# A change to a kernel

A Trainium2 kernel in Tile. Each change is traced through the code before it is run; then its result is given, and at the end why.

## The inputs

From the reference program:

~~~python
D_MODEL = 1024
BATCH = 1
SEQ = 256
DEPTH = 2
MIX_WIDTH = D_MODEL
MLA_HEADS = 8
MLA_V = (MIX_WIDTH // 2) // MLA_HEADS
MLA_NOPE = 64
MLA_ROPE = 32
MLA_Q_LORA = D_MODEL // 4
MLA_KV_LORA = D_MODEL // 8
FOX_HEADS = 8
FOX_HEAD_DIM = (MIX_WIDTH // 2) // FOX_HEADS
FOX_W = FOX_HEADS * FOX_HEAD_DIM
IN_SPLITS = (MLA_Q_LORA, MLA_KV_LORA, MLA_ROPE, FOX_W, FOX_W, FOX_W, FOX_HEADS)
IN_COLS = sum(IN_SPLITS)
Q_BLOCK = 128
ROPE_THETA = 10000.0
D_FF = D_MODEL * 7 // 2
N_EXPERTS = 8
TOP_K = 2
EPS = 1e-6
DEPTH_2 = 1
HEAD_DIM = 64
RWKV_HEADS = 8
RWKV_DIM = RWKV_HEADS * HEAD_DIM
LORA_W = 64
LORA_A = 64
LORA_G = 128
RWKV_COLS = 3 * RWKV_DIM + LORA_W + LORA_A + LORA_G
ATTN_PATTERNS = ((128, 1), (512, 4), (2048, 16))
ATTN_HEADS_PER_GROUP = 4
ATTN_HEADS = ATTN_HEADS_PER_GROUP * len(ATTN_PATTERNS)
ATTN_DIM = ATTN_HEADS * HEAD_DIM
ATTN_COLS = 3 * ATTN_DIM
ATTN_OUT_DIM = ATTN_HEADS_PER_GROUP * HEAD_DIM
ROT_DIM = HEAD_DIM // 4
ROPE_THETA_2 = 500000.0
def setup_inputs(seed=0):
    out = dict(first_inputs(seed))
    for name, value in second_inputs(seed + 1).items():
        if name != "x":
            out[name + "_2"] = value
    return out
def setup_inputs(seed=0):
    import zlib
    import numpy as np
    out = dict(_drawn_inputs(seed))
    spreads = {}
    factors = {'q_norm_g': 3.171,
     'norm1_g_2': 2.999,
     'a_gate0_2': 2.722,
     'gn_w_2': 25.458,
     'gn_b_2': 22.396,
     'q_norm_g_2': 6.99,
     'k_norm_g_2': 8.0,
     'b_merge_2': 6.474,
     'b_router_group_2': 33.715,
     'b_router_expert_2': 38.968,
     'norm2_g_2': 7.449}
    for name, (base, spread) in spreads.items():
        noise = np.random.default_rng([zlib.crc32(name.encode()), seed]).standard_normal(out[name].shape)
        drawn = base * np.exp(spread * noise) if base else spread * noise
        out[name] = jnp.asarray(drawn.astype(out[name].dtype))
    for name, factor in factors.items():
        out[name] = (out[name] * factor).astype(out[name].dtype)
    return out
~~~

## The kernel

This version passes the check below. Parts that the changes do not touch are left out, as marked.

~~~python
import math
from contextlib import ExitStack
import numpy as np
import concourse.bass as bass
import concourse.tile as tile
from concourse import mybir
FT = mybir.dt.float32
FR = mybir.dt.float32r
I32 = mybir.dt.int32
AF = mybir.ActivationFunctionType
OP = mybir.AluOpType
AX = mybir.AxisListType
# ... lines 13 to 130 left out
class Ring:
# ... lines 132 to 139 left out
    def pump(self, limit=None):
        while self.issued < len(self.queue) and self.issued != limit:
            src = [s for s in self.sources if s[2] < s[1] and (s[3] is None or self.issued < s[3])]
            if not src:
                break
            src = src[0]
            src[2] += 1
            view, parts = self.queue[self.issued]
            t = src[0].tile([P, src[4]], FT, tag="w", name=f"w{self.issued}")
            for dst, ap in parts:
                self.eng.dma_start(out=dst(t), in_=ap)
            self.live.append(view(t))
            self.held.append(src)
            self.issued += 1
    def get(self):
        self.pump()
        return self.live.pop(0)
    def free(self, n=1):
        for _ in range(n):
            self.held.pop(0)[2] -= 1
        self.pump()
class Kern:
    def __init__(self, tc, I, out, ctx):
        self.tc, self.nc, self.I, self.out, self.ctx = tc, tc.nc, I, out, ctx
        nc = self.nc
        self.const = ctx.enter_context(tc.tile_pool(name="const", bufs=1))
        self.ringp = ctx.enter_context(tc.tile_pool(name="ring", bufs=NRING))
        self.ring = Ring(nc, nc.sync)
        self.ring.add(self.ringp, NRING, width=4160)
    def c(self, name):
        for cat, t in ((CAT, "C"), (CAT1, "C1"), (CAT2, "C2"), (CAT3, "C3")):
            if name in cat:
                o, w = cat[name]
                return getattr(self, t)[:, o:o + w]
        raise KeyError(name)
    def colblocks(self, w, n0, n1, step=512):
        for a in range(n0, n1, step):
            b = min(a + step, n1)
            self.ring.plan(
                lambda t, k=w.shape[0] // P, n=b - a: t[:, :k * n].rearrange("p (c n) -> p c n", c=k),
                [(lambda t, k=w.shape[0] // P, n=b - a: t[:, :k * n].rearrange("p (c n) -> p c n", c=k),
                  w[:, a:b].rearrange("(c p) n -> p c n", p=P))])
    def rowblocks(self, w, k0, k1):
        n = w.shape[1]
        g = 4096 // n
        for a in range(k0, k1, g):
            b = min(a + g, k1)
            f = lambda t, k=b - a: t[:, :k * n].rearrange("p (c n) -> p c n", c=k)
            self.ring.plan(f, [(f, w[a * P:b * P, :].rearrange("(c p) n -> p c n", p=P))])
    def vector_rows(self, pool, eng, names, tag="vr"):
        rows = pool.tile([P, P], FT, name="vr", tag=tag, bufs=1)
        r, at = 0, []
        for name in names:
            a = self.I[name]
            k = int(np.prod(a.shape)) // P
            eng.dma_start(out=rows[r:r + k, :], in_=bass.AP(tensor=a.tensor, offset=a.offset, ap=[[P, k], [1, P]]))
            at.append((name, r, k, a.shape[0] if len(a.shape) > 1 else 1))
            r += k
        return rows, r, at
    def vector_cols(self, psum, rows, r, at, tag="vps"):
        cols = self.b1c.tile([P, r], FT, name="vc_" + at[0][0])
        ps = psum.tile([P, 512], FT, name="vps", tag=tag, bufs=1)
        self.nc.tensor.transpose(ps[:, :r], rows[:r, :], self.ident[:r, :r])
        self.nc.vector.tensor_copy(cols, ps[:, :r])
        for name, o, k, lead in at:
            k //= lead
            self.vec[name] = [cols[:, o + j * k:o + (j + 1) * k] for j in range(lead)]
    def setup_routers(self):
        nc, I = self.nc, self.I
        self.rw1 = self.b1c.tile([P, NC, 32], FT, name="rw1")
        nc.vector.memset(self.rw1, 0.0)
        nc.sync.dma_start(out=self.rw1[:, :, 0:8], in_=I["router_w"][0].rearrange("(c p) e -> p c e", p=P))
        self.rw2 = self.c2.tile([P, NC, 64], FT, name="rw2")
        nc.vector.memset(self.rw2, 0.0)
        nc.sync.dma_start(out=self.rw2[:, :, 0:4], in_=I["w_router_group_2"][0].rearrange("(c p) e -> p c e", p=P))
        nc.sync.dma_start(out=self.rw2[:, :, 4:36], in_=I["w_router_expert_2"][0].rearrange("(c p) e -> p c e", p=P))
        self.rb2 = self.c2.tile([P, 36], FT, name="rb2")
        for n, o, k in (("b_router_group_2", 0, 4), ("b_router_expert_2", 4, 32)):
            nc.sync.dma_start(out=self.rb2[:, o:o + k], in_=bass.AP(tensor=I[n].tensor, offset=I[n].offset,
                                                                      ap=[[0, P], [1, k]]))
    def start(self):
        nc, tc, I = self.nc, self.tc, self.I
        self.C = self.const.tile([P, CONST.shape[1]], FT, name="C")
        self.ident = self.c("ident")
        self.epst = self.const.tile([P, 1], FT, name="epst")
        nc.vector.memset(self.epst, EPS)
        self.dummy = self.const.tile([P, 1], FT, name="dummy")
        self.rst = self.const.tile([P, 2, T], FT, name="rst")
        self.vec = {}
        with tc.tile_pool(name="xld", bufs=2) as xp, tc.tile_pool(name="xps", bufs=2, space=PSUM) as pp:
            xs = [xp.tile([P, D], FT, name="x", tag="x") for t in range(NT)]
            nc.sync.dma_start(out=self.C, in_=I["_const"])
            first = self.vector_rows(xp, nc.sync, ["c", "attn_norm_g", "ada_b"])
            self.ring.pump(0)
            for t in range(NT):
                nc.sync.dma_start(out=xs[t], in_=I["x"][0, t * P:(t + 1) * P, :])
            second = self.vector_rows(xp, nc.sync, [
                "ffn_norm_g", "final_norm_g", "q_norm_g", "kv_norm_g", "mla_out_g", "fox_out_g"], "vr2")
            self.ring.pump(1)
            self.C1 = self.b1d.tile([P, CONST1.shape[1]], FT, name="C1")
            nc.sync.dma_start(out=self.C1, in_=I["_const1"])
            self.rope1 = self.b1d.tile([P, 2, T], FT, name="rope1")
            scratch = xp.tile([P, 3, T], FT, tag="rs", name="rs", bufs=2)
            self.load_positions(nc.sync, I["positions"], scratch)
            self.rope2 = self.c2.tile([P, 2, T], FT, tag="rope2", name="rope2")
            scratch2 = xp.tile([P, 3, T], FT, tag="rs", name="rs", bufs=2)
            self.load_positions(nc.sync, I["positions_2"], scratch2)
            self.fb = self.b1d.tile([P, 2, 8], FT, name="fb")
            nc.sync.dma_start(out=self.fb, in_=bass.AP(
                tensor=I["fox_forget_b"].tensor, offset=I["fox_forget_b"].offset, ap=[[0, P], [1, 16]]))
            self.ring.pump()
            self.vector_cols(pp, *first)
            self.ada_prep()
            for t in range(NT):
                for c0 in range(0, NC, 4):
                    ps = pp.tile([P, 4, P], FT, name="xps", tag="xps")
                    for c in range(4):
                        nc.tensor.transpose(ps[:, c], xs[t][:, (c0 + c) * P:(c0 + c + 1) * P], self.ident)
                    nc.vector.tensor_copy(self.xT[:, c0:c0 + 4, t * P:(t + 1) * P], ps)
            self.vector_cols(pp, *second)
            self.rope_table(scratch, self.c("invf1"), self.c("sgn1"), self.rope1)
            self.rope_table(scratch2, self.c("invf2"), self.c("sgn2"), self.rope2)
    def stat(self, pool, ps, src, first, last, scale=1.0, tag="sq", bufs=2):
        sq = pool.tile([P, T], FT, tag=tag, name="sq", bufs=bufs)[:, :src.shape[-1]]
        self.nc.scalar.activation(sq, src, AF.Square, scale=scale)
        self.nc.tensor.matmul(ps, self.c("ones"), sq, start=first, stop=last)
    def stat_end(self, r, ps, n, eps):
        self.nc.scalar.activation(r, ps, AF.Sqrt, bias=eps, scale=1.0 / n)
        self.nc.vector.reciprocal(r, r)
    def rstd(self, pool, psum, chunks, n, eps, name, tag="n"):
        k = len(chunks)
        ps = psum.tile([P, 512], FT, tag=tag, name="rps", **({"bufs": 1} if tag == "n" else {}))[:, :T]
        for j, ch in enumerate(chunks):
            self.stat(pool, ps, ch, j == 0, j == k - 1)
        r = pool.tile([P, T], FT, tag="rstd", name=name, bufs=2)
        self.stat_end(r, ps, n, eps)
        return r
    def preload(self, func, after=None):
        if after is None:
            self.nc.scalar.activation(self.dummy, self.epst, func)
        else:
            self.nc.scalar.activation(self.dummy, after[:, 0:1], func, bias=self.epst, scale=0.0)
    def rms_mod(self, pool, g1, shift, r):
        nc = self.nc
        h = pool.tile([P, NC, T], FT, tag="h", name="h")
        for c in range(NC):
            nc.vector.scalar_tensor_tensor(h[:, c], self.xT[:, c], g1[:, c:c + 1], r, op0=OP.mult, op1=OP.mult)
            if shift is not None:
                nc.scalar.activation(h[:, c], h[:, c], AF.Identity, bias=shift[:, c:c + 1])
        return h
    def rms_mod_parts(self, pool, tmp, g1, shift, r):
        nc = self.nc
        hi, lo = self.pair(pool, [P, NC, T], "hs")
        for c in range(NC):
            t = tmp.tile([P, T], FT, tag="ht", name="ht", bufs=2)
            nc.vector.scalar_tensor_tensor(t, self.xT[:, c], g1[:, c:c + 1], r, op0=OP.mult, op1=OP.mult)
            nc.scalar.activation(hi[:, c], t, AF.Identity, bias=shift[:, c:c + 1])
            nc.vector.scalar_tensor_tensor(lo[:, c], t, shift[:, c:c + 1], hi[:, c].bitcast(FT),
                                           op0=OP.add, op1=OP.subtract)
        return hi, lo
    def pair(self, pool, shape, tag, bufs=1):
        return [pool.tile(shape, FR, tag=tag + x, name=tag + x, bufs=bufs) for x in "hl"]
    def split(self, hi, lo, src):
        self.nc.scalar.activation(hi, src, AF.Copy)
        self.nc.vector.tensor_tensor(lo, src, hi.bitcast(FT), op=OP.subtract)
    def split_w(self, pool, W, n0, m, bufs=4):
        K = W.shape[1]
        parts = [t[:, :K * m].rearrange("p (k m) -> p k m", k=K) for t in self.pair(pool, [P, 1024], "ws", bufs)]
        self.split(*parts, W[:, :, n0:n0 + m])
        return parts
    def product(self, ps, a, b, start, stop):
        pe = self.nc.tensor
        pe.matmul(ps, a[0], b[0], start=start, stop=False)
        pe.matmul(ps, a[0], b[1], start=False, stop=False)
        pe.matmul(ps, a[1], b[0], start=False, stop=stop)
    def gemm3(self, ps, w, h):
        K = w[0].shape[1]
        for k in range(K):
            self.product(ps, [x[:, k] for x in w], [x[:, k] for x in h], k == 0, k == K - 1)
    def gemm_t(self, ps, W, n0, m, h, ks=None):
        K = W.shape[1]
        for k in range(K):
            self.nc.tensor.matmul(ps, W[:, k, n0:n0 + m], h[:, k], start=(k == 0), stop=(k == K - 1))
    def ada_prep(self):
        nc = self.nc
        self.cpad = self.b1d.tile([P, NC, 32], FT, name="cpad")
        nc.vector.memset(self.cpad, 0.0)
        nc.scalar.activation(self.cpad[:, :, 0], self.vec["c"][0], AF.Silu)
        self.mod = [self.b1c.tile([P, 48], FT, name=f"mod{l}") for l in range(2)]
        self.g1 = [self.b1c.tile([P, 2, NC], FT, name=f"g1_{l}") for l in range(2)]
    def ada_step(self, l, j, pool, psum, tag="g"):
        nc = self.nc
        W = self.ring.get()
        ps = psum.tile([P, 512], FT, tag=tag, name="aps")
        for k in range(NC):
            for g in range(4):
                nc.tensor.matmul(ps[32 * g:32 * g + 32, :P], self.cpad[:, k], W[:, k, g * P:(g + 1) * P],
                                 start=(k == 0), stop=(k == NC - 1))
        self.ring.free()
        row = pool.tile([P, P], FT, tag="arow", name="arow")
        nc.scalar.activation(row, ps[:, :P], AF.Copy)
        ps2 = psum.tile([P, 512], FT, tag=tag, name="aps2")
        nc.tensor.transpose(ps2[:, :P], row, self.ident)
        self.ada_end(l, j, ps2[:, 0:P:32])
    def ada_sums(self, l, j, W, acc, k0, k1):
        vec = self.nc.vector
        for k in range(k0, k1):
            c = self.cpad[:, k, 0:1]
            if k:
                vec.scalar_tensor_tensor(acc, W[:, k], c, acc, op0=OP.mult, op1=OP.add)
            else:
                vec.tensor_scalar(acc, W[:, k], c, None, op0=OP.mult)
    def ada_sums_end(self, l, j, acc, pool, psum):
        nc = self.nc
        ps = psum.tile([P, 2, P], FT, tag="a", name="aps", bufs=1)
        for g in range(4):
            nc.tensor.matmul(ps[32 * g:32 * g + 32, 0], self.c("ones")[:, :32], acc[:, g * P:(g + 1) * P],
                             start=True, stop=True)
        row = pool.tile([P, P], FT, tag="arow", name="arow")
        nc.scalar.activation(row, ps[:, 0], AF.Copy)
        nc.tensor.transpose(ps[:, 1], row, self.ident)
        self.ada_end(l, j, ps[:, 1, 0:P:32])
    def ada_end(self, l, j, ps):
        nc = self.nc
        nc.vector.tensor_add(self.mod[l][:, 4 * j:4 * j + 4], ps, self.vec["ada_b"][l][:, 4 * j:4 * j + 4])
        for which, (sc, name) in enumerate(((1, "attn_norm_g"), (4, "ffn_norm_g"))):
            if j == 2 * sc + 1:
                nc.vector.scalar_tensor_tensor(self.g1[l][:, which], self.mod[l][:, 8 * sc:8 * sc + 8], 1.0,
                                               self.vec[name][l], op0=OP.add, op1=OP.mult)
    def load_positions(self, eng, positions, s):
        eng.dma_start(out=s[:, 0].bitcast(I32), in_=bass.AP(
            tensor=positions.tensor, offset=positions.offset, ap=[[0, P], [1, T]]))
    def rope_table(self, s, invf, sgn, out):
        nc = self.nc
        pi, ang, k = s[:, 0].bitcast(I32), s[:, 1], s[:, 2]
        nc.vector.tensor_copy(k, pi)
        nc.vector.tensor_scalar(ang, k, invf, None, op0=OP.mult)
        nc.vector.tensor_scalar(k, ang, 1.0 / TWO_PI, None, op0=OP.mult)
        nc.vector.tensor_scalar(k, k, ROUND, None, op0=OP.add)
        nc.vector.tensor_scalar(k, k, -ROUND, None, op0=OP.add)
        nc.vector.scalar_tensor_tensor(ang, k, -PI_A, ang, op0=OP.mult, op1=OP.add)
        nc.vector.scalar_tensor_tensor(ang, k, -PI_B, ang, op0=OP.mult, op1=OP.add)
        nc.vector.tensor_scalar(ang, ang, 3.1415925, -3.1415925, op0=OP.min, op1=OP.max)
        nc.scalar.activation(out[:, 1], ang, AF.Sin)
        nc.scalar.activation(k, ang, AF.Sin, scale=0.5)
        nc.vector.tensor_mul(k, k, k)
        nc.vector.tensor_scalar(out[:, 0], k, -2.0, 1.0, op0=OP.mult, op1=OP.add)
        nc.vector.tensor_scalar(out[:, 1], out[:, 1], sgn, None, op0=OP.mult)
def _spread(n, what):
    m = len(what)
    return {i: what[i * m // n] for i in range(n) if i * m // n != (i + 1) * m // n}
class Block1(Kern):
    ADA0 = 2, 3, 0, 1
    def plan_mixer(self, l, fill):
        I = self.I
        w = I["w_in"][l]
        self.colblocks(w, 0, 416, 416)
        self.ring.plan(
            lambda t: (t[:, :1536].rearrange("p (c n) -> p c n", c=2), t[:, 1536:2560]),
            [(lambda t: t[:, :1536].rearrange("p (c n) -> p c n", c=2),
              I["w_uq"][l].rearrange("(c p) n -> p c n", p=P)),
             (lambda t: t[:, 1536:2560], I["w_ukv"][l])])
        fill(1)
        self.colblocks(w, 416, 928)
        fill(1)
# ... lines 405 to 411 stand in the diff
        dst = self.pair(pool, [P, 4, T], "on")
        for j in range(4):
            o = pool.tile([P, T], FT, tag="ht", name="on", bufs=2)
            nc.vector.scalar_tensor_tensor(o, src[:, j], g[:, j:j + 1], r, op0=OP.mult, op1=OP.mult)
            self.split(dst[0][:, j], dst[1][:, j], o)
        return dst
    def mixer(self, l, pool, keep, psum, fill):
        nc, ring = self.nc, self.ring
        act, vec, pool_e, pe = nc.scalar, nc.vector, nc.gpsimd, nc.tensor
        mod = self.mod[l]
        def mm(shape, name, tag="sc", bufs=2):
            return psum.tile(shape, FT, tag=tag, name=name, bufs=bufs)
        def g(shape, name):
            return psum.tile(shape, FT, tag="g", name=name)
        if l == 0:
            ps = psum.tile([P, 512], FT, tag="n", name="rps", bufs=1)[:, :T]
            for c in range(NC):
                self.stat(keep, ps, self.xT[:, c], c == 0, c == NC - 1)
            self.stat_end(self.rst[:, 0], ps, D, self.epst)
        hs = self.rms_mod_parts(pool, keep, self.g1[l][:, 0], mod[:, 0:8], self.rst[:, 0])
        WA = ring.get()
        krs = pool.tile([P, NC, 64], FT, tag="kw", name="krs")
        vec.tensor_copy(krs[:, :, 0:32], WA[:, :, 384:416])
        vec.tensor_copy(krs[:, :, 32:48], WA[:, :, 400:416])
        vec.tensor_copy(krs[:, :, 48:64], WA[:, :, 384:400])
        pa, pb = g([P, 2, T], "pa"), g([P, 2, T], "pb")
        for m in range(3):
            self.gemm3((pa[:, m] if m < 2 else pb[:, 0]), self.split_w(keep, WA, m * P, P, 2), hs)
        self.gemm3(pb[:64, 1], self.split_w(keep, krs, 0, 64, 2), hs)
        ring.free()
        c3 = pool.tile([P, 3, T], FT, tag="c3", name="c3")
        act.activation(c3[:, 0:2], pa, AF.Copy)
        act.activation(c3[:, 2], pb[:, 0], AF.Copy)
        cos, sin = self.rope1[:, 0], self.rope1[:, 1]
        kr = pool.tile([P, 2, T], FT, tag="rt", name="kr")[:32]
        vec.tensor_mul(kr[:, 0], pb[0:32, 1], cos[0:32])
        vec.tensor_mul(kr[:, 1], pb[32:64, 1], sin[32:64])
        vec.tensor_add(kr[:, 0], kr[:, 0], kr[:, 1])
        k96 = pool.tile([96, 8, T], FT, tag="k96", name="k96")
        pool_e.tensor_copy(k96[64:96], kr[:, 0, None, :].to_broadcast([32, 8, T]))
        WQ, WKV = ring.get()
        wq8 = WQ.rearrange("p c (h n) -> p c h n", h=8)
        wkv8 = WKV.rearrange("p (h n) -> p h n", h=8)
        qw = pool.tile([P, 2, 1024], FT, tag="qw", name="qw")
        kw = pool.tile([P, 512], FT, tag="kw", name="kw")
        v4 = lambda k, o, n: qw[:, k, o:o + 8 * n].rearrange("p (h n) -> p h n", h=8)
        for k in range(2):
            sw = v4(k, 256, 32)
            vec.tensor_copy(v4(k, 0, 32), wq8[:, k, :, 64:96])
            vec.tensor_copy(sw[:, :, 0:16], wq8[:, k, :, 80:96])
            vec.tensor_copy(sw[:, :, 16:32], wq8[:, k, :, 64:80])
            vec.tensor_copy(v4(k, 512, 64), wq8[:, k, :, 0:64])
        vec.tensor_copy(kw.rearrange("p (h n) -> p h n", h=8), wkv8[:, :, 0:64])
        rq = self.rstd(keep, psum, [c3[:, 0], c3[:, 1]], 256, self.epst, "rq")
        rk = self.rstd(keep, psum, [c3[:, 2]], 128, self.epst, "rk")
        for j in range(3):
            gn = self.vec["q_norm_g"][l][:, j:j + 1] if j < 2 else self.vec["kv_norm_g"][l]
            vec.scalar_tensor_tensor(c3[:, j], c3[:, j], gn, rq if j < 2 else rk, op0=OP.mult, op1=OP.mult)
        q96 = pool.tile([96, 8, T], FT, tag="q96", name="q96")
        for gr in range(2):
            rt = pool.tile([P, 2, T], FT, tag="rt", name="rt")
            px = mm([P, 2, T], "px")
            for i in range(2):
                for k in range(2):
                    o = 256 * i + P * gr
                    pe.matmul(px[:, i], qw[:, k, o:o + P], c3[:, k], start=(k == 0), stop=(k == 1))
            vec.tensor_mul(rt[:, 0], px[:, 0], cos)
            vec.tensor_mul(rt[:, 1], px[:, 1], sin)
            for j in range(4):
                b = slice(32 * j, 32 * j + 32)
                vec.tensor_add(q96[64:96, 4 * gr + j], rt[b, 0], rt[b, 1])
        for hp in range(4):
            pn = mm([P, 2, T], "pn")
            for k in range(2):
                pe.matmul(pn[:, 0], qw[:, k, 512 + P * hp:512 + P * hp + P], c3[:, k], start=(k == 0), stop=(k == 1))
            pe.matmul(pn[:, 1], kw[:, P * hp:P * hp + P], c3[:, 2], start=True, stop=True)
            for j in range(2):
                act.activation(q96[0:64, 2 * hp + j], pn[64 * j:64 * j + 64, 0], AF.Copy)
                vec.tensor_copy(k96[0:64, 2 * hp + j], pn[64 * j:64 * j + 64, 1])
        vm = pool.tile([P, NT, 512], FT, tag="vm", name="vm")
        for t in range(NT):
            pv = mm([P, 512], "pv")
            pe.matmul(pv, c3[:, 2, t * P:(t + 1) * P], wkv8[:, :, 64:128], start=True, stop=True)
            act.activation(vm[:, t], pv, AF.Copy)
        ring.free()
        fill(1)
        cm = self.c("causal")
        parts = ((0, P, 0, P), (P, 384, P, T))
        def attend(score, V, scale, name, between=lambda: None):
            oT = pool.tile([P, 4, T], FT, tag="oT", name="oT")
            for hp in range(4):
                s = pool.tile([P, 2, 384], FT, tag="s", name="s", bufs=3)
                mx = pool.tile([P, 4, 2, 2], FT, tag="mx", name="mx", bufs=4)
                for j in range(2):
                    ps = mm([P, 512], "sc")
                    for i, (o0, o1, q0, k1) in enumerate(parts):
                        score(ps, 2 * hp + j, o0, o1, q0, k1)
                        vec.tensor_tensor_reduce(s[:, j, o0:o1], ps[:, o0:o1], cm[:, T - k1:], 1.0, NEG,
                                                 op0=OP.add, op1=OP.max, accum_out=mx[:, 0, j, i:i + 1])
                vec.tensor_scalar(mx[:, 1], mx[:, 0], -scale, None, op0=OP.mult)
                for j in range(2):
                    for i, (o0, o1, q0, k1) in enumerate(parts):
                        act.activation(s[:, j, o0:o1], s[:, j, o0:o1], AF.Exp, bias=mx[:, 1, j, i:i + 1], scale=scale,
                                       accum_out=mx[:, 2, j, i:i + 1])
                vec.reciprocal(mx[:, 3], mx[:, 2])
                po = mm([P, 512], "po", "po", 1)
                for j in range(2):
                    hh, b = 2 * hp + j, 64 * j
                    for i, (o0, o1, q0, k1) in enumerate(parts):
                        vec.tensor_scalar(s[:, j, o0:o1], s[:, j, o0:o1], mx[:, 3, j, i:i + 1], None, op0=OP.mult)
                    pt = mm([P, 512], "pt", "pt")
                    for q in range(3):
                        pe.transpose(pt[:, q * P:(q + 1) * P], s[:, j, q * P:(q + 1) * P], self.ident)
                    pT = pool.tile([P, 384], FT, tag="pT", name="pT", bufs=3)
                    (act.copy if j else vec.tensor_copy)(pT, pt[:, :384])
                    pe.matmul(po[b:b + 64, :T], V[:, 0, hh * 64:hh * 64 + 64], pT[:, 0:T], start=True, stop=False,
                              skip_group_check=True)
                    pe.matmul(po[b:b + 64, P:T], V[:, 1, hh * 64:hh * 64 + 64], pT[:, T:384], start=False, stop=True,
                              skip_group_check=True)
                act.copy(oT[:, hp], po[:, :T])
            between()
            return self.out_norm(keep, psum, oT, self.vec[name][l])
        def mla(ps, i, o0, o1, q0, k1):
            pe.matmul(ps[:, o0:o1], q96[:, i, q0:q0 + P], k96[:, i, 0:k1], start=True, stop=True)
        on = attend(mla, vm, 96.0 ** -0.5, "mla_out_g")
        sel = self.c("sel8")[0:8, 0:8, None].to_broadcast([8, 8, T])
        qf = pool.tile([104, 8, T], FT, tag="qw", name="qf")
        kf = pool.tile([104, 8, T], FT, tag="kf", name="kf")
        pool_e.memset(kf[64:96], 0.0)
        pool_e.memset(kf[96:104], 1.0)
        pool_e.memset(qf[64:96], 0.0)
        pool_e.tensor_copy(qf[64:72], sel)
        for dst in (qf, kf):
            W = ring.get()
            for m in range(4):
                ps = g([P, 512], "fps")
                self.gemm3(ps[:, :T], self.split_w(keep, W, m * P, P, 2), hs)
                act.activation(dst[0:64, 2 * m], ps[0:64, :T], AF.Copy)
                vec.tensor_copy(dst[0:64, 2 * m + 1], ps[64:128, :T])
            ring.free()
            fill(1)
        W = ring.get()
        vf = pool.tile([P, NT, 512], FT, tag="vf", name="vf")
        pl = psum.tile([P, NT, 8], FT, tag="n", name="pl", bufs=1)
        w = self.split_w(keep, W, 512, 8, 2)
        for t in range(NT):
            for k in range(NC):
                self.product(pl[:, t], [x[:, k, t * P:(t + 1) * P] for x in hs], [x[:, k] for x in w],
                             k == 0, k == NC - 1)
        pv = [g([P, 512], "fv") for _ in range(NT)]
        for k0 in range(0, NC, 2):
            w = self.split_w(keep, W[:, k0:k0 + 2], 0, 512, 2)
            for k in range(2):
                for t in range(NT):
                    self.product(pv[t], [x[:, k0 + k, t * P:(t + 1) * P] for x in hs], [x[:, k] for x in w],
                                 k0 + k == 0, k0 + k == NC - 1)
# ... lines 568 to 574 stand in the diff
        vec.scalar_tensor_tensor(z[:, 1], z[:, 0], -1.0, z[:, 0], op0=OP.mult, op1=OP.max)
        act.activation(z[:, 1], z[:, 1], AF.Exp, scale=-1.0)
        act.activation(z[:, 1], z[:, 1], AF.Ln, bias=1.0)
        vec.scalar_tensor_tensor(z[:, 2], z[:, 0], 0.0, z[:, 1], op0=OP.min, op1=OP.subtract)
        lf = z[:, 2].rearrange("p (t h) -> p t h", t=NT)
        pf = psum.tile([P, 512], FT, tag="n", name="pf", bufs=1)
        pe.matmul(pf[:8, :T], lf[:, 0], self.c("tri1"), start=True, stop=False, skip_group_check=True)
        pe.matmul(pf[:8, P:T], lf[:, 1], self.c("tri1")[:, :P], start=False, stop=True, skip_group_check=True)
        f8 = keep.tile([P, T], FT, tag="ht", name="f8", bufs=2)[:8]
        act.activation(f8, pf[:8, :T], AF.Copy, scale=8.0)
        vec.tensor_mul(qf[96:104], f8[:, None, :].to_broadcast([8, 8, T]), sel)
        act.activation(kf[64:72], pf[:8, None, :T].to_broadcast([8, 8, T]), AF.Copy, scale=-8.0)
        def fox(ps, i, o0, o1, q0, k1):
            pe.matmul(ps[:, o0:o1], qf[:, i, q0:q0 + P], kf[:, i, 0:k1], start=True, stop=True)
        on = attend(fox, vf, 0.125, "fox_out_g", lambda: self.mixer_out(l, on, keep, psum))
        return on
    def mixer_end(self, l, on, pool, psum):
        ps = psum.tile([P, 512], FT, tag="n", name="rps", bufs=1)[:, :T]
        self.mixer_out(l, on, pool, psum, ps)
        self.stat_end(self.rst[:, 0], ps, D, self.epst)
    def residual(self, ps, c, g, tok=slice(0, T)):
        x = self.xT[:, c, tok]
        self.nc.vector.scalar_tensor_tensor(x, ps, g[:, c:c + 1], x, op0=OP.mult, op1=OP.add)
    def mixer_out(self, l, on, pool, psum, sums=None):
        W = self.ring.get()
        for c in range(NC):
            ps = psum.tile([P, 512], FT, tag="g", name="wo")
            self.gemm3(ps[:, :T], self.split_w(pool, W, c * P, P, 2), on)
            self.residual(ps[:, :T], c, self.mod[l][:, 16:24])
            if sums is not None and c:
                self.stat(pool, sums, self.xT[:, c - 1], c == 1, False)
# ... lines 606 to 612 stand in the diff
        f = lambda t: t[:, :4096].rearrange("p (i c n) -> p i c n", i=2, c=NC)
        for n in range(14):
            self.ring.plan(f, [(lambda t, i=i: f(t)[:, i],
                                I[w][0, :, 256 * n:256 * n + 256].rearrange("(c p) n -> p c n", p=P))
                               for i, w in enumerate(("dense_w_gate", "dense_w_up"))])
            fill(n)
        for n in range(7):
            self.rowblocks(I["dense_w_down"][0], 4 * n, 4 * n + 4)
            fill(14 + n)
    def ffn(self, l, hs, psum, pool):
        nc, pe = self.nc, self.nc.tensor
        def ada(i):
            if i not in self.ADA:
                yield
                yield
                return
            W = self.ring.get()
            acc = pool.tile([P, D], FT, tag="y", name="acc")[:, :512]
            self.ada_sums(*self.ADA[i], W, acc, 0, 4)
            yield
            self.ada_sums(*self.ADA[i], W, acc, 4, NC)
            self.ada_sums_end(*self.ADA[i], acc, pool, psum)
            self.ring.free()
            yield
        hid = self.pair(pool, [P, 28, T], "hid")
        for n in range(14):
            W = self.ring.get()
            more = ada(n)
            for m in range(2):
                f = 2 * n + m
                pg = psum.tile([P, 512], FT, tag="g", name="pg")
                for i in range(2):
                    self.gemm3(pg[:, i * T:(i + 1) * T], self.split_w(pool, W[:, i], m * P, P), hs)
                sg = pool.tile([P, 2, T], FT, tag="sg", name="sg", bufs=2)
                nc.scalar.activation(sg[:, 0], pg[:, :T], AF.Silu)
                nc.vector.tensor_mul(sg[:, 1], sg[:, 0], pg[:, T:])
                self.split(hid[0][:, f], hid[1][:, f], sg[:, 1])
                if m:
                    self.ring.free()
                next(more)
        self.preload(AF.Sqrt, hid[0][:, 27].bitcast(FT))
        acc = [psum.tile([P, 512], FT, tag="acc", name=f"acc{i}", bufs=4) for i in range(4)]
        for n in range(7):
            W = self.ring.get()
            ws = [self.split_w(pool, W[:, k:k + 1], 0, D, 4) for k in range(4)]
            def down(k, t):
                f = 4 * n + k
                for o in range(2):
                    self.product(acc[2 * t + o], [x[:, f, t * P:(t + 1) * P] for x in hid],
                                 [x[:, 0, 512 * o:512 * o + 512] for x in ws[k]], f == 0, f == 27)
            more = ada(14 + n)
            for i in range(8):
                down(*((i // 2, i % 2) if n < 6 else (i % 4, i // 4)))
                if i == 7:
                    self.ring.free()
                if i % 4 == 3:
                    next(more)
        sums = psum.tile([P, 512], FT, tag="n", name="rps", bufs=1)
        for t in range(NT):
            tok = slice(t * P, (t + 1) * P)
            y = pool.tile([P, D], FT, tag="y", name="y")
            for o in range(2):
                (nc.scalar.copy if o else nc.vector.tensor_copy)(y[:, 512 * o:512 * o + 512], acc[2 * t + o])
            for c0 in range(0, NC, 4):
                ps = psum.tile([P, 4, P], FT, tag="g", name="yt")
                for c in range(4):
                    pe.transpose(ps[:, c], y[:, (c0 + c) * P:(c0 + c + 1) * P], self.ident)
                for c in range(4):
                    self.residual(ps[:, c], c0 + c, self.mod[l][:, 40:48], tok)
            for c in range(NC):
                self.stat(pool, sums[:, tok], self.xT[:, c, tok], c == 0, c == NC - 1)
        self.stat_end(self.rst[:, 0], sums[:, :T], D, self.epst)
    def plan_block1(self):
        I = self.I
        def ada(l, j, end=12):
            js = iter(range(j, end))
            def fill(n):
                for _, j in zip(range(n), js):
                    self.colblocks(I["ada_w"][l], 512 * j, 512 * j + 512)
            return fill
# ... lines 693 to 700 left out
        self.plan_mixer(0, ada(0, 4, self.DONE))
# ... lines 702 to 705 left out
    def block1_dense(self, ring1=lambda: None):
        tc = self.tc
        def ada(l, j, pool, psum, end=12, tag="g"):
            js = iter(range(j, end))
            def fill(n):
                for _, j in zip(range(n), js):
                    self.ada_step(l, j, pool, psum, tag)
            return fill
        def mix(l):
            with tc.tile_pool(name="b1", bufs=1) as keep, tc.tile_pool(name="ps1", bufs=2, space=PSUM) as psum:
                with tc.tile_pool(name="b1a", bufs=1) as pool:
# ... lines 717 to 719 left out
                    on = self.mixer(l, pool, keep, psum, (lambda n: None) if l else ada(0, 4, pool, psum, self.DONE))
# ... lines 721 to 812 left out
        tc, ring = self.tc, self.ring
# ... lines 814 to 1140 left out
        nc, tc, ring = self.nc, self.tc, self.ring
# ... lines 1142 to 1404 left out
        nc, tc, ring = self.nc, self.tc, self.ring
# ... lines 1406 to 1503 left out
        nc, ring = self.nc, self.ring
# ... lines 1505 to 1514 left out
        nc, vec, ring = self.nc, self.nc.vector, self.ring
# ... lines 1516 to 1609 left out
        tc, ring = self.tc, self.ring
# ... lines 1611 to 1742 left out
def program(tc, I, out):
    with ExitStack() as ctx:
# ... lines 1745 to 1754 left out
        with ExitStack() as C2:
            K.c2 = C2.enter_context(tc.tile_pool(name="c2", bufs=1, side="right"))
            with tc.tile_pool(name="b1c", bufs=1) as K.b1c:
                with ExitStack() as X:
                    K.ring.add(X.enter_context(tc.tile_pool(name="ringx", bufs=2, side="right")), 2, n1, True, 4160)
                    def ring1():
                        K.ring.add(X.enter_context(tc.tile_pool(name="ringy", bufs=3, side="right")), 3, n1)
                        K.ring.pump()
# ... lines 1763 to 1800 left out
~~~

## The check

Each version is built for the chip and then run in the instruction-level simulator with its race detector on. The run must end, and the outputs must be finite and agree with the reference within bounds. A version can fail by a data race, a semaphore race, a deadlock, NaN or inf, wrong values, a read of memory that it has not written, or a refusal by the build. The simulator fills memory that was never written with NaN and refuses most reads of bytes that still belong to an earlier tile. Tile gives a tile its slot at its first write; tiles of one tag take their slots in the order in which the code first writes them, while other ready work may be reordered; a deadlock over slots is found when the kernel is built.

## Change 1, to the kernel above

~~~diff
--- before.py
+++ after.py
@@ -405,7 +405,7 @@
         self.colblocks(w, 928, 1440)
         fill(1)
         self.colblocks(w, 1440, 1960, 520)
-        fill(3)
+        fill(1)
     def out_norm(self, pool, psum, src, g):
         nc = self.nc
         r = self.rstd(pool, psum, [src[:, j] for j in range(4)], 512, self.epst, "ro")
@@ -568,7 +568,7 @@
         for t in range(NT):
             act.activation(vf[:, t], pv[t], AF.Copy)
         ring.free()
-        fill(3)
+        fill(1)
         z = pool.tile([P, 3, NT * 8], FT, tag="fz", name="fz")
         zz = z[:, 0].rearrange("p (t h) -> p t h", t=NT)
         vec.tensor_add(zz, pl, self.fb[:, l, None, :].to_broadcast([P, NT, 8]))
@@ -606,7 +606,7 @@
         self.ring.free()
         if sums is not None:
             self.stat(pool, sums, self.xT[:, NC - 1], False, True)
-    DONE = 10
+    DONE = 8
     ADA = _spread(21, [divmod(j, 12) for j in range(DONE, 24)])
     def plan_ffn(self, fill):
         I = self.I
~~~

### Trace

**Step 1. The hunks.**
- Hunk 1, `plan_mixer`: the last `fill(3)` becomes `fill(1)`, so fewer `ada_w` blocks are queued on the weight ring after columns 1440 to 1960.
- Hunk 2, `mixer`: the matching `fill(3)` becomes `fill(1)`, so fewer `ada_step` calls run (ring slots, PSUM tag, `arow`, `mod`, `g1`).
- Hunk 3: `DONE` goes from 10 to 8. This moves the `end` of both layer-0 `ada` fills and the list behind `ADA`, which `ffn` consumes with `ada_sums` (tag `y`, PSUM tag `a`).

**Step 2. Do planner and consumer still agree over the mixer?**
The planner runs `self.plan_mixer(0, ada(0, 4, self.DONE))`, so js = 4..7. Its fills are 1, 1, 1, 1: j=4 after `w_uq`/`w_ukv`, j=5 after columns 416 to 928, j=6 after 928 to 1440, j=7 after 1440 to 1960.
The consumer gets WA, then WQ/WKV, then `fill(1)` for j=4. The `for dst in (qf, kf)` loop gets a block and fills j=5, then another and fills j=6. The value block follows, then `fill(1)` for j=7. The orders match one for one, and both iterators are exhausted exactly at 8. No ring mismatch arises here.

**Step 3. The new `ADA`.**
`range(8, 24)` gives m=16 over n=21. Trip i=0: 0 and 0, no entry. i=1: 16//21=0 and 32//21=1, entry what[0]=(0,8). i=2: 1 and 48//21=2, entry what[1]=(0,9). Middle, i=10: 160//21=7 and 176//21=8, entry what[7]=(1,3). Last, i=20: 320//21=15 and 16, entry (1,11). All 16 items are placed.
The lines that plan them through `plan_ffn(fill)` are left out (693 to 705); whether they index `ADA` is not visible.

**Step 4. Do ring holds inside `ffn` stay in order?**
At n=1, `W` is obtained, then at the first `next(more)` the ada block. After m=1 `self.ring.free()` pops the older entry, and `next(more)` ends with its own `self.ring.free()`. In the down loop, i=3 gets the ada block, and i=7 frees the down block, then the ada block. FIFO holds. `acc` is written at k=0 by `tensor_scalar` before it accumulates, so that buffer is sound too.

**Step 5. Which columns of `mod[0]` are ready, and when?**
`ada_end` writes `self.mod[l][:, 4 * j:4 * j + 4]`. `ADA0 = 2, 3, 0, 1` names columns 0 to 15, which the mixer needs (`mod[:, 0:8]` and `g1[l][:, 0]`); its use is in unseen lines. The mixer's j=4..7 write columns 16 to 31. `mixer_out` reads `mod[l][:, 16:24]`, written by j=4 and 5: this closes. Columns 32 to 39 come from j=8 and 9, now inside `ffn`. Columns 40 to 47 come from j=10 and 11, and are read by `residual(..., self.mod[l][:, 40:48], tok)` after all 21 trips: this closes.

**Step 6. Who needs columns 32 to 39?**
`ada_end` pairs `(4, "ffn_norm_g")` with `if j == 2 * sc + 1`, that is j=9, and there writes `self.g1[l][:, which]` with which=1 from `mod[l][:, 32:40]`. This is the only printed write to `g1[0][:, 1]`. `ada_prep` allocates `g1` without a memset.
It is the scale of the FFN norm. `ffn(self, l, hs, psum, pool)` takes the normalised pair `hs` as an argument, so `hs` is traced before `ffn` starts. The call making it is left out, but the name and `rms_mod_parts`, with its `g1[:, c:c + 1]`, show what it requires.

**Step 7. Does j=9 come in time?**
Before the change, `DONE = 10` ran j=8 and 9 in the mixer's `fill(3)`, leaving only the late gate to `ffn`. Now (0,9) runs at n=2, after `gemm3(..., hs)` has consumed `hs` at n=0. A tile dependency cannot order a read after a write that comes later in the program; the later write only waits for the read. So `scalar_tensor_tensor(t, self.xT[:, c], g1[:, c:c + 1], r, ...)` takes `g1[0][:, 1]` while it is unwritten: 8 fp32 values per partition, which the simulator holds as NaN.

**Step 8. Weighing.**
The premature read is fixed by program order and holds on every schedule. No earlier deadlock or space fault was found. The forecast is a read of never-written memory in the dense FFN norm.

Verdict before the run: it reads memory that it has not written, or goes out of bounds (chance of passing: 4 in 100).

### Result

The version read memory that it had not written, or went out of bounds.

~~~text
RuntimeError: Attempt to read data for sbuf tensor g1_0_132 (id: 29) accessed memory that's uninitialized
~~~

## Why change 1 failed

Another version passed the same check. Against the failing version:

~~~diff
--- before.py
+++ after.py
@@ -235,7 +235,7 @@
                 nc.sync.dma_start(out=xs[t], in_=I["x"][0, t * P:(t + 1) * P, :])
             second = self.vector_rows(xp, nc.sync, [
                 "ffn_norm_g", "final_norm_g", "q_norm_g", "kv_norm_g", "mla_out_g", "fox_out_g"], "vr2")
-            self.ring.pump(1)
+            self.ring.pump(0)
             self.C1 = self.b1d.tile([P, CONST1.shape[1]], FT, name="C1")
             nc.sync.dma_start(out=self.C1, in_=I["_const1"])
             self.rope1 = self.b1d.tile([P, 2, T], FT, name="rope1")
@@ -401,11 +401,11 @@
              (lambda t: t[:, 1536:2560], I["w_ukv"][l])])
         fill(1)
         self.colblocks(w, 416, 928)
-        fill(1)
+        fill(2)
         self.colblocks(w, 928, 1440)
-        fill(1)
+        fill(2)
         self.colblocks(w, 1440, 1960, 520)
-        fill(1)
+        fill(2)
     def out_norm(self, pool, psum, src, g):
         nc = self.nc
         r = self.rstd(pool, psum, [src[:, j] for j in range(4)], 512, self.epst, "ro")
@@ -549,7 +549,7 @@
                 act.activation(dst[0:64, 2 * m], ps[0:64, :T], AF.Copy)
                 vec.tensor_copy(dst[0:64, 2 * m + 1], ps[64:128, :T])
             ring.free()
-            fill(1)
+            fill(2)
         W = ring.get()
         vf = pool.tile([P, NT, 512], FT, tag="vf", name="vf")
         pl = psum.tile([P, NT, 8], FT, tag="n", name="pl", bufs=1)
@@ -568,7 +568,7 @@
         for t in range(NT):
             act.activation(vf[:, t], pv[t], AF.Copy)
         ring.free()
-        fill(1)
+        fill(2)
         z = pool.tile([P, 3, NT * 8], FT, tag="fz", name="fz")
         zz = z[:, 0].rearrange("p (t h) -> p t h", t=NT)
         vec.tensor_add(zz, pl, self.fb[:, l, None, :].to_broadcast([P, NT, 8]))
@@ -606,7 +606,7 @@
         self.ring.free()
         if sums is not None:
             self.stat(pool, sums, self.xT[:, NC - 1], False, True)
-    DONE = 8
+    DONE = 10
     ADA = _spread(21, [divmod(j, 12) for j in range(DONE, 24)])
     def plan_ffn(self, fill):
         I = self.I
~~~

`g1_0_132` points to `self.g1[0]`. Its half 0 is filled at j=3, which `ADA0 = 2, 3, 0, 1` still covers. Half 1, the FFN scale, is filled only by `ada_end` under `if j == 2 * sc + 1` with sc=4, that is j=9, and `ada_prep` sets no initial value. With `DONE = 8` the mixer's js are 4 to 7, and `_spread` puts (0,9) at trip 2 of `ffn`. `ffn` takes `hs` as an argument, so `hs` is computed earlier, likely by `rms_mod_parts` reading `g1[:, c:c + 1]` while the eight columns are unwritten. The call is in left-out lines, and the message names the tensor but not the reading instruction.

The repair sets `DONE = 10` and the fills to 1, 2, 2, 2 in planner and consumer alike. It also turns `self.ring.pump(1)` into `self.ring.pump(0)`, which changes only when weight blocks are issued and writes nothing of `g1`. That gives j=4, then 5 and 6, then 7 and 8, then the remaining 9. So j=9 ends inside the mixer. This cures the order rather than silencing the check. The kernel before the change did the same with fills 1, 1, 1, 3.

The rule comes from the code: a scale must be written before the instruction that uses it in program order. A chip would be harmed too, since it would multiply by whatever SBUF held (not run).

The trace in hindsight. The forecast was right. Steps 6 and 7 decided it, by tying half 1 of `g1[0]` to j=9 and placing (0,9) at n=2. One side remark in step 7 is false: "leaving only the late gate to `ffn`". With `DONE = 10` the list `range(DONE, 24)` has 14 items: (0,10), (0,11) and all twelve of layer 1. The recounts in step 3 hold (what[0] at i=1, what[7] at i=10, what[15] at i=20). Step 6 rested on the left-out call that makes `hs`; the message confirms an unwritten `g1_0`. Step 3 left the `ADA` planning lines open, and the result does not settle those.

To carry over. When a change moves the boundary between work done early and work spread over a later phase, list what each moved item writes and check that its first reader, including one that prepares the later phase's arguments, still comes after it.
